# A change to a kernel

A Trainium2 kernel in raw Bass. Each change is traced through the code before it is run; then its result is given, and at the end why.

## The inputs

From the reference program:

~~~python
D_MODEL = 1024
BATCH = 1
SEQ = 512
DEPTH = 2
GRID_W = 64
CTX_LEN = 256
EPS = 1e-6
NEG_INF = -1e30
MIX_WIDTH = D_MODEL
A_GROUPS = 4
A_CHUNK = 128
A_WIDTH = MIX_WIDTH // 2
A_GDIM = A_WIDTH // A_GROUPS
B_HEADS = 8
B_WIDTH = MIX_WIDTH - A_WIDTH
B_HDIM = B_WIDTH // B_HEADS
NA_ROWS = 8
NA_COLS = 16
NA_QCB = NA_COLS
NA_KCB = 2 * NA_COLS
C_HEADS = 16
C_KV_HEADS = 4
C_HDIM = D_MODEL // C_HEADS
C_QBLOCK = 128
ROPE_THETA = 10000.0
D_FF = 2816
CONV_W = 3
N_EVEN = (DEPTH + 1) // 2
N_ODD = DEPTH // 2
IN_AB = 2 * A_WIDTH + 3 * B_WIDTH
IN_C = (C_HEADS + 2 * C_KV_HEADS) * C_HDIM
HEAD_DIM = 64
MLA_HEADS = 6
MLA_NOPE = 64
MLA_ROPE = 32
MLA_V = 64
MLA_QK = MLA_NOPE + MLA_ROPE
Q_LORA = 256
KV_LORA = 128
SWA_HEADS = 6
SWA_KV_HEADS = 2
SWA_GROUP = SWA_HEADS // SWA_KV_HEADS
WINDOW = 128
SB_HEADS = 4
BLOCK = 128
NUM_BUCKETS = 32
MAX_DISTANCE = 128
MLA_WIDTH = MLA_HEADS * MLA_V
SWA_WIDTH = SWA_HEADS * HEAD_DIM
SB_WIDTH = SB_HEADS * HEAD_DIM
def setup_inputs(seed=0):
    out = dict(first_inputs(seed))
    for name, value in second_inputs(seed + 1).items():
        if name != "x":
            out[name + "_2"] = value
    return out
def setup_inputs(seed=0):
    import zlib
    import numpy as np
    out = dict(_drawn_inputs(seed))
    spreads = {}
    factors = {'a_b_s': 2.946,
     'a_v_g': 5.291,
     'b_rpb': 5.953,
     'c_q_g': 8.0,
     'c_k_g': 8.0,
     'conv_b': 5.393,
     'q_a_norm_2': 8.0,
     'mla_q_norm_2': 8.0,
     'mla_k_norm_2': 8.0,
     'swa_q_norm_2': 7.894,
     'swa_k_norm_2': 8.0,
     'sinks_2': 200.0,
     'rel_bias_2': 2.862}
    for name, (base, spread) in spreads.items():
        noise = np.random.default_rng([zlib.crc32(name.encode()), seed]).standard_normal(out[name].shape)
        drawn = base * np.exp(spread * noise) if base else spread * noise
        out[name] = __import__('jax').numpy.asarray(drawn.astype(out[name].dtype))
    for name, factor in factors.items():
        out[name] = (out[name] * factor).astype(out[name].dtype)
    return out
~~~

## The kernel

This version passes the check below. Parts that the changes do not touch are left out, as marked.

~~~python
from contextlib import ExitStack
import numpy as np
import concourse.bass as bass
from concourse import mybir
F32 = mybir.dt.float32
F32R = mybir.dt.float32r
I32 = mybir.dt.int32
ALU = mybir.AluOpType
ACT = mybir.ActivationFunctionType
AX_X = mybir.AxisListType.X
P = 128
D = 1024
KT = D // P
TX = 512
TC = 256
T0 = TX + TC
# ... lines 17 to 19 left out
BANK = 512
CH = 1024
RAW = 6
# ... lines 23 to 29 stand in the diff
THETA = 10000.0
QC = [8 * b + i + 4 * j for b in range(2) for i in range(4) for j in range(2)]
# ... lines 32 to 38 stand in the diff
    NCOL += _k
def parts(T):
# ... lines 41 to 47 stand in the diff
        self.K, self.sem = K, K.sem
        self.base, self.c_next = dict(K.total), len(K.chunks)
        counts = self.counts()
        self.ring_before, K.ring_now = K.ring_now, None
# ... lines 52 to 56 left out
    def counts(self):
        return {}
    def at(self, name, n=0):
        return self.base.get(name, 0) + n
    def ring(self, T):
        return 3 if T == T0 else 6
    def ring_counts(self, T, n):
        self.ring_T = T
        R = self.ring(T)
        c = {f"out_free{s}": len(range(s, n, R)) for s in range(R)}
        c["out_ready"] = n
        return c
    def slot(self, T, i, n=None):
        w = 1024 if T == T0 else 512
        s = i % self.ring(T)
        return self.K.pf[:, s * w:s * w + (T if n is None else n)]
# ... lines 73 to 94 left out
    def ahead(self, sp):
        for c in range(RAW):
            load_chunk(self.K, sp, self.c_next + c)
    def sp(self, e): pass
    def pe(self, e): pass
    def act(self, e): pass
    def dve(self, e): pass
# ... lines 102 to 104 left out
def up_chunk(K, w, col, used, n=P):
# ... lines 106 to 108 left out
def load_chunk(K, sp, c, n=0, src=None):
    if c < K.loaded or c >= len(K.chunks):
        return
    K.loaded = c + 1
    own, a, b, _ = K.chunks[c]
    src = own if src is None else src
    if c >= RAW:
        sp.wait_ge(K.sem["w_lo"], c - RAW + 1 + n * LC)
    dst = K.raw[:, c % RAW, 0:a * b].rearrange("p (a b) -> p a b", a=a)
    sp.dma_start(dst, src).then_inc(K.sem[f"raw_in{c % RAW}"], 16)
def split_hi(K, act, c, n=0):
# ... lines 120 to 123 left out
    if c >= HL:
        act.wait_ge(K.sem["out_ready"], K.chunks[c - HL][3] + n * LT)
    act.activation(K.whi[:, c % HL, 0:a * b], K.raw[:, c % RAW, 0:a * b], ACT.Copy).then_inc(K.sem["w_hi"], 1)
def split_lo(K, pool, c, n=0):
# ... lines 128 to 130 left out
    pool.wait_ge(K.sem["w_hi"], c + 1 + n * LC)
    pool.tensor_tensor(K.wlo[:, c % HL, 0:a * b], K.raw[:, c % RAW, 0:a * b],
                       K.whi[:, c % HL, 0:a * b].bitcast(F32), ALU.subtract).then_inc(K.sem["w_lo"], 1)
def chunk_ops(K, pe, c, n=0):
    pe.wait_ge(K.sem["w_lo"], c + 1 + n * LC)
    _, a, b, _ = K.chunks[c]
    return [w[:, c % HL, 0:a * b].rearrange("p (a b) -> p a b", a=a) for w in (K.whi, K.wlo)]
def three(pe, out, lhs, rhs, first, last):
    (lh, ll), (rh, rl) = lhs, rhs
    pe.matmul(out, lh, rh, start=first, stop=False)
    pe.matmul(out, lh, rl, start=False, stop=False)
# ... lines 142 to 175 stand in the diff
        K = self.K
        self.settled(e)
        e.wait_ge(K.sem["rows_in"], self.at("rows_in", 16 * len(self.vectors)))
        for v in range(len(self.vectors)):
            e.activation(self.row(v), K.ada_acc[:, v, :], ACT.Silu).then_inc(self.sem["silu_ready"], 1)
# ... lines 181 to 208 stand in the diff
        self.K, self.tasks, self.t0, self.rows = K, tasks, K.ada_tasks, K.rows
# ... lines 210 to 224 stand in the diff
                     K.w_ada_rows[bass.ds((8 * t + q) * P + n * (16 * P), P), :]).then_inc(there, 16)
    def acc(self, dve, i, q, n=0):
        K, t = self.K, self.t0 + i
# ... lines 228 to 230 left out
        if c > 0:
            dve.wait_ge(K.sem["ada_used"], c + n * 16)
        if q == 0 and t > 0:
            dve.wait_ge(K.sem["ada_read"], t + n * 2)
        last = len(self.tasks[i]) - 1
        for v in range(last + 1):
            ins = dve.tensor_tensor_reduce(out=chunk if v == last else K.ada_acc[:, 0, :], in0=chunk, in1=self.rows.row(v),
                                           scale=1.0, scalar=0.0, op0=ALU.mult, op1=ALU.add,
                                           accum_out=K.ada_sum[:, 8 * v + q:8 * v + q + 1])
        ins.then_inc(K.sem["ada_used"], 1)
# ... lines 241 to 265 stand in the diff
    e.wait_ge(ph.free(T, i), ph.is_read(T, i))
    e.scalar_tensor_tensor(out=tmp, in0=tmp, scalar=-0.5 / n, in1=r, op0=ALU.mult, op1=ALU.mult).then_inc(K.sem["dve_step"], 1)
    e.wait_ge(K.sem["dve_step"], K.step())
    e.scalar_tensor_tensor(out=r, in0=tmp, scalar=1.5, in1=r, op0=ALU.add, op1=ALU.mult).then_inc(K.sem["dve_step"], 1)
    e.wait_ge(K.sem["dve_step"], K.step())
class Modulated(Phase):
# ... lines 272 to 275 left out
    def gains(self, e, s):
        K = self.K
        g, _, scale = self.pre[s]
        e.scalar_tensor_tensor(
            out=K.coef[:, 16 * s + 8:16 * s + 16], in0=K.mod[:, scale:scale + 8],
            scalar=1.0, in1=K.cols[:, g:g + 8], op0=ALU.add, op1=ALU.mult).then_inc(K.sem["dve_step"], 1)
        e.wait_ge(K.sem["dve_step"], K.step())
    def high(self, e):
        K = self.K
        for k in range(8):
            e.wait_ge(self.sem["xm_full"], self.at("xm_full", k + 1))
            for s, (a, w) in enumerate(parts(self.T)):
                shift = self.pre[s][1] + k
                ins = e.activation(K.xhi[:, k, a:a + w], self.product(k)[:, a:a + w], ACT.Identity,
                                   bias=K.mod[:, shift:shift + 1])
            ins.then_inc(self.sem["xm_hi"], 1)
    def low(self, e):
        K, T = self.K, self.T
# ... lines 294 to 312 left out
class Norm(Modulated):
    def __init__(self, K, T, post, pre):
        self.T, self.post, self.pre = T, post, pre
        self.norm_y = post is not None and post[0][0] is not None
        self.sums = self.norm_y + (pre is not None)
        super().__init__(K)
        self.y_read = K.y_read if post is not None else None
    def counts(self):
        c = self.ring_counts(self.T, self.sums)
        c.update(sq_ready=8 * self.sums, sq_used=7 * self.sums, r0_ready=self.sums)
# ... lines 323 to 327 left out
    def h_there(self, act, k):
        if self.post is not None:
            act.wait_ge(self.sem["h_ready"], self.at("h_ready", k + 1))
    def squares(self, act, n, src, ready):
        K, T = self.K, self.T
# ... lines 333 to 337 left out
        act.wait_ge(self.sem["out_ready"], self.at("out_ready", n + 1))
        act.activation(K.rstd[:, 0:T], self.slot(T, n), ACT.Abs_reciprocal_sqrt, bias=K.eps[:, 0:1]).then_inc(self.sem["r0_ready"], 1)
    def act(self, e):
        K, T = self.K, self.T
        if self.norm_y:
            self.squares(e, 0, K.y, self.y_read)
        if self.pre is not None:
            self.squares(e, self.sums - 1, K.h, self.h_there)
            self.high(e)
    def pe(self, e):
        K, T = self.K, self.T
# ... lines 349 to 356 left out
    def rsqrt(self, e, n):
        e.wait_ge(self.sem["r0_ready"], self.at("r0_ready", n + 1))
        newton(self, e, self.slot(self.T, n), self.K.rstd[:, 0:self.T], self.K.t2[:, 1, 0:self.T], self.T, n)
    def dve(self, e):
        K, T = self.K, self.T
# ... lines 362 to 369 left out
                ins.then_inc(K.sem["dve_step"], 1)
                e.wait_ge(K.sem["dve_step"], K.step())
# ... lines 372 to 380 left out
                    e.tensor_tensor(K.t2[:, k % 2, 0:T], src, K.rstd[:, 0:T], ALU.mult).then_inc(K.sem["dve_step"], 1)
                    e.wait_ge(K.sem["dve_step"], K.step())
# ... lines 383 to 388 left out
        if self.pre is not None:
            if self.post is not None:
# ... lines 391 to 396 stand in the diff
        super().__init__(K)
        self.h_done, self.ada_read, self.summed = K.h_done, K.ada_tasks, 0
        self.split_after, self.done = [], 0
        K.phases[-2].norm = self
    def counts(self):
        return dict(sq_ready=8, sq_used=8, r0_ready=1, xm_full=8, xm_hi=8, x_ready=8)
# ... lines 403 to 407 left out
    def sum(self, e, k):
        if k < 0:
            return
        if k == 0:
            e.wait_ge(self.sem["ada_read"], self.ada_read)
# ... lines 413 to 416 left out
    def pe(self, e):
        for k in range(self.summed, 8):
            self.sum(e, k)
    def squared(self, e, k):
        K = self.K
# ... lines 422 to 432 left out
        K = self.K
# ... lines 434 to 441 left out
        K = self.K
# ... lines 443 to 445 left out
        e.scalar_tensor_tensor(out=tmp, in0=self.total(), scalar=EPS, in1=r, op0=ALU.add, op1=ALU.mult).then_inc(K.sem["dve_step"], 1)
        e.wait_ge(K.sem["dve_step"], K.step())
        e.scalar_tensor_tensor(out=tmp, in0=tmp, scalar=-0.5, in1=r, op0=ALU.mult, op1=ALU.mult).then_inc(K.sem["dve_step"], 1)
        e.wait_ge(K.sem["dve_step"], K.step())
        e.scalar_tensor_tensor(out=r, in0=tmp, scalar=1.5, in1=r, op0=ALU.add, op1=ALU.mult).then_inc(K.sem["dve_step"], 1)
        e.wait_ge(K.sem["dve_step"], K.step())
        self.low(e)
class Gate:
    def __init__(self, gate, factor):
        self.gate, self.factor = gate, factor
    def begin(self, K, e):
        e.tensor_scalar(K.coef[:, 0:8], K.mod[:, self.gate:self.gate + 8], self.factor, None,
                        ALU.mult).then_inc(K.sem["dve_step"], 1)
        e.wait_ge(K.sem["dve_step"], K.step())
# ... lines 460 to 462 left out
class Proj(Phase):
    def __init__(self, K, T, w, jobs, x_wait=None, tasks=(), gate=None):
        self.T, self.x_wait, self.gate, self.norm = T, x_wait, gate, None
        self.half = T // P // 2
        self.products = []
        c = len(K.chunks)
        for job in jobs:
            col, n, tok, _ = job
            own = tuple(range(c, c + (n // P if n > P else 1)))
# ... lines 472 to 474 left out
        self.ada = Ada(K, list(tasks))
        self.c0 = len(K.chunks)
        for i, ((col, n, tok, _), t, own) in enumerate(self.products):
            if t:
                continue
            cols = list(range(col, col + n, P))
# ... lines 481 to 485 left out
    def counts(self):
        return self.ring_counts(self.T, len(self.products))
# ... lines 488 to 490 left out
    def sp(self, e):
        self.ahead(e)
        for i in range(self.n):
            load_chunk(self.K, e, self.c0 + i + HL)
            for g, q in self.rows_at(i):
                self.ada.load(e, g, q)
    def two(self, w, own, k):
        s = [c % HL for c in own]
        if len(s) == 1:
# ... lines 500 to 505 stand in the diff
        for i in range(pair):
            self.take(e, T, i)
        ws = [chunk_ops(K, e, own[0]) for _, _, own in self.products[:pair]]
        for k in range(8) if pair else ():
            self.x_wait(e, k)
            for i, (wh, wl) in enumerate(ws):
                n = self.products[i][0][1]
                for a, w in parts(T):
                    ins = three(e, self.slot(T, i)[0:n, a:a + w], (wh[:, k, :], wl[:, k, :]),
# ... lines 515 to 522 stand in the diff
                    if i == 0 and self.x_wait:
                        self.x_wait(e, k)
                    for a, w in parts(T):
                        ins = three(e, self.slot(T, i)[0:n, a:a + w], (wh[:, k, :], wl[:, k, :]),
# ... lines 527 to 536 stand in the diff
                                    (self.two(K.whi, own, k), self.two(K.wlo, own, k)), k == 0, k == 7)
            ins.then_inc(self.sem["out_ready"], 1)
            if self.norm:
                self.norm.sum(e, i - 3)
    def act(self, e):
        T = self.T
        for i, ((_, n, _, read), tok, own) in enumerate(self.products):
            if tok is None:
# ... lines 545 to 551 left out
                e.wait_ge(self.sem["out_ready"], self.at("out_ready", i + 1))
                read(e, self.slot(T, i)).then_inc(self.free(T, i), 1)
            else:
                e.wait_ge(self.sem["out_ready"], self.at("out_ready", i + 1))
# ... lines 556 to 568 left out
                e.wait_ge(self.sem["out_ready"], self.at("out_ready", m + 1))
# ... lines 570 to 573 left out
class Ffn(Phase):
    def __init__(self, K, T, w_up, w_down, a_col, g_col, conv, tasks, gate=None):
        self.gate, self.norm = gate, None
        self.T, self.w_up, self.w_down, self.a_col, self.g_col, self.conv = T, w_up, w_down, a_col, g_col, conv
        super().__init__(K)
        self.ada = Ada(K, tasks)
# ... lines 580 to 589 left out
        K.y_read = K.h_done = lambda e, k: e.wait_ge(self.free(T, self.down_tile(GRP, k)), self.is_read(T, self.down_tile(GRP, k)))
    def counts(self):
        c = self.ring_counts(self.T, 12 * GRP)
        c.update(tap=4 * GRP if self.conv is not None else 0, gate=2 * GRP, prod=2 * GRP, act_hi=2 * GRP,
                 act_lo=2 * GRP)
        return c
# ... lines 596 to 612 left out
    def run(self, e, body, mod=False):
# ... lines 614 to 633 left out
        K = self.K
# ... lines 635 to 666 left out
        K, T = self.K, self.T
# ... lines 668 to 681 left out
                                ins.then_inc(self.sem["out_ready"], 1)
# ... lines 683 to 690 left out
                    ins.then_inc(self.sem["out_ready"], 1)
# ... lines 692 to 703 left out
                    ins.then_inc(self.sem["out_ready"], 1)
# ... lines 705 to 708 left out
        K, T = self.K, self.T
# ... lines 710 to 714 left out
                    e.wait_ge(self.sem["out_ready"], self.at("out_ready", t + 1 + n * LT))
# ... lines 716 to 729 left out
                    e.wait_ge(self.sem["out_ready"], self.at("out_ready", self.down_tile(j - 1, 7) + 1 + n * LT))
# ... lines 731 to 739 left out
        K, T = self.K, self.T
# ... lines 741 to 769 left out
                e.wait_ge(self.sem["out_ready"], self.at("out_ready", t + 1 + n * LT))
# ... lines 771 to 789 left out
        ins.then_inc(self.K.sem["dve_step"], 1)
        e.wait_ge(self.K.sem["dve_step"], self.steps0 + 4 * j + q + 1 + n * 8)
    def pool(self, e):
        K, T = self.K, self.T
        def body(e, j, n):
# ... lines 795 to 803 left out
            if j > 0:
# ... lines 805 to 815 stand in the diff
        nt = T0 // P
        for t in range(nt):
            ins = e.bn_stats(K.bst[:, t * 6:t * 6 + 6], K.vtok[:, t, :])
        ins.then_inc(K.sem["dve_step"], 1)
        e.wait_ge(K.sem["dve_step"], K.step())
        for t in range(nt):
            ins = e.bn_aggr(K.bag[:, t, :], K.bst[:, t * 6:t * 6 + 6])
        ins.then_inc(self.sem["var_ready"], 1)
        e.wait_ge(self.sem["std_ready"], self.at("std_ready", 1))
        e.reciprocal(K.bag[:, :, 1], K.bag[:, :, 1]).then_inc(K.sem["dve_step"], 1)
        e.wait_ge(K.sem["dve_step"], K.step())
        for t in range(nt):
# ... lines 828 to 833 stand in the diff
            bs = K.b_s[:, g * P:(g + 1) * P].unsqueeze(1).to_broadcast([P, nt, P])
            ins = e.scalar_tensor_tensor(out=K.sT[:, g, :].rearrange("p (n i) -> p n i", n=nt), in0=src,
# ... lines 836 to 848 stand in the diff
                ins = e.matmul(self.slot(T0, g)[:, t * P:(t + 1) * P], K.vtok[:, t, g * P:(g + 1) * P],
                               K.w_s[:, g * P:(g + 1) * P], start=True, stop=True)
            ins.then_inc(self.sem["out_ready"], 1)
class Split(Phase):
    def __init__(self, K, srcs, T, ready, first=0):
        self.srcs, self.T, self.first, self.ready = srcs, T, first, ready
        super().__init__(K)
    def counts(self):
        return {"mix_hi": len(self.srcs), "mix_lo": len(self.srcs)}
    def act(self, e):
        K, T = self.K, self.T
        self.drained(e)
        e.wait_ge(self.sem[self.ready], self.at(self.ready))
        for i, src in enumerate(self.srcs):
            e.activation(K.xhi[:, self.first + i, 0:T], src, ACT.Copy).then_inc(self.sem["mix_hi"], 1)
    def pool(self, e):
        K, T = self.K, self.T
        for i, src in enumerate(self.srcs):
# ... lines 867 to 870 left out
    def __init__(self, heads, tiles, out, half=0, biased=False, diag=False, sinks=None):
        self.heads, self.tiles, self.out, self.half = heads, tiles, out, half
        self.biased, self.diag, self.sinks = biased, diag, sinks
class Bias:
    def __init__(self, n, raws, load, prepare, tile, free):
        self.n, self.raws, self.load, self.prepare, self.tile, self.free = n, raws, load, prepare, tile, free
class Attn(Phase):
    def __init__(self, K, groups, bias=None):
        self.groups, self.bias, self.pt_all = groups, bias, K.pt
# ... lines 880 to 887 left out
        self.ada_read = K.ada_tasks
# ... lines 889 to 931 left out
        K, bias = self.K, self.bias
# ... lines 933 to 935 left out
        e.wait_ge(K.sem["ada_read"], self.ada_read)
        e.wait_ge(self.sem["rpb_in"], self.at("rpb_in"))
# ... lines 938 to 947 left out
        bias = self.bias
# ... lines 949 to 957 left out
        K, n = self.K, len(self.steps)
# ... lines 959 to 1055 left out
        K, n = self.K, len(self.steps)
# ... lines 1057 to 1069 left out
                    e.tensor_reduce(m, x[:, w:], AX_X, ALU.max).then_inc(K.sem["dve_step"], 1)
                    e.wait_ge(K.sem["dve_step"], K.step())
                e.tensor_tensor_reduce(out=x[:, 0:w], in0=x[:, 0:w], in1=bias, scale=1.0, scalar=first, op0=ALU.add,
                                       op1=ALU.max, accum_out=m).then_inc(K.sem["dve_step"], 1)
                e.wait_ge(K.sem["dve_step"], K.step())
# ... lines 1075 to 1078 left out
                e.tensor_tensor(d, d, K.causal[:, :], ALU.add).then_inc(K.sem["dve_step"], 1)
                e.wait_ge(K.sem["dve_step"], K.step())
# ... lines 1081 to 1085 left out
                e.tensor_tensor(total, total, self.stat(3, s, j), ALU.add).then_inc(K.sem["dve_step"], 1)
                e.wait_ge(K.sem["dve_step"], K.step())
# ... lines 1088 to 1120 left out
    def counts(self):
        c = self.ring_counts(self.T, len(self.order))
        n = len(self.tiles)
        c.update(sq_ready=n, r0_ready=n, qn_ready=n, qc_ready=sum(t["rope"] is not None for t in self.tiles))
        return c
    def sp(self, e):
        for i in range(len(self.chunks)):
            load_chunk(self.K, e, self.c0 + i)
# ... lines 1129 to 1237 left out
    def __init__(self, K, groups):
        self.groups = groups
        super().__init__(K)
    def counts(self):
        c = self.ring_counts(TX, len(self.groups))
        c.update(sq_ready=sum(len(g[0]) for g in self.groups), sq_used=sum(len(g[0]) - 1 for g in self.groups),
                 r0_ready=len(self.groups), gn_ready=len(self.groups))
        return c
# ... lines 1246 to 1282 left out
    def __init__(self, K):
        self.pos, self.rtmp = K.pos_i, K.rtmp
        super().__init__(K)
    def counts(self):
        return {"ang_ready": 2, "cs_ready": 2}
# ... lines 1288 to 1323 left out
    def act(self, e):
        K = self.K
        e.wait_ge(self.sem["ang_ready"], self.at("ang_ready", 2))
        for t in (K.cosT, K.sinT):
            e.activation(t, t, ACT.Sin).then_inc(self.sem["cs_ready"], 1)
class BiasTable(Phase):
    def __init__(self, K, heads, tables):
        self.pos, self.heads, self.tables = K.pos_i, heads, tables
        super().__init__(K)
    def counts(self):
        return {"bias_ready": 1}
# ... lines 1335 to 1381 left out
    def __init__(self, K, heads, tables):
        self.heads, self.tables = heads, tables
        super().__init__(K)
    def counts(self):
        return {"bias_kept": 16 * len(self.heads)}
# ... lines 1387 to 1393 left out
class Stick(Phase):
    WIDTH = [(4 - kt) * P for kt in range(4)]
    PLACE = [0, 512, 896, 1152]
    def __init__(self, K, heads):
        self.heads, self.pairs = heads, len(heads) // 2
        super().__init__(K)
    def counts(self):
        n, np_ = 8 * self.pairs, self.pairs
        return dict(z_ready=n, st_abs=2 * n, st_e=n, st_nl=n, a_ready=n, lg_ready=n, st_exp=n,
                    so_ready=np_, st_done=np_)
# ... lines 1404 to 1416 left out
    def sp(self, e):
        self.ahead(e)
# ... lines 1419 to 1424 stand in the diff
                e.wait_ge(self.sem["st_nl"], self.at("st_nl", 2 * i - 2))
# ... lines 1426 to 1517 left out
class MlaValues(Phase):
    def __init__(self, K, uq, ukv):
        self.uq, self.ukv = uq, ukv
        super().__init__(K)
    def counts(self):
        return dict(self.ring_counts(TX, 4), mw_in=32)
    def sp(self, e):
        K = self.K
        self.ahead(e)
        e.wait_ge(self.sem["st_done"], self.at("st_done"))
        e.dma_start(K.wuq, self.uq.rearrange("(k p) n -> p k n", p=P)).then_inc(K.sem["mw_in"], 16)
        e.dma_start(K.wukv, self.ukv).then_inc(K.sem["mw_in"], 16)
    def pe(self, e):
# ... lines 1531 to 1533 left out
        for t in range(4):
# ... lines 1535 to 1537 left out
            e.matmul(out, K.ckv[:, 0, t * P:(t + 1) * P], rhs, start=True, stop=True).then_inc(self.sem["out_ready"], 1)
    def act(self, e):
        K = self.K
        for t in range(4):
            e.wait_ge(self.sem["out_ready"], self.at("out_ready", t + 1))
# ... lines 1543 to 1549 stand in the diff
        + [f"raw_in{i}" for i in range(RAW)] + [f"out_free{i}" for i in range(6)]
        + [f"first_rows{i}" for i in range(FIRST)]
# ... lines 1552 to 1554 left out
def tokens_to(dst, col, func=ACT.Copy):
    return lambda e, src, t: e.activation(dst[:, t:t + src.shape[1], col:col + src.shape[2]], src, func)
class Keep:
    def step(self):
        self.steps += 1
        return self.steps
def build(nc, io, out, stop=None):
# ... lines 1562 to 1568 stand in the diff
            return to.enter_context(nc.sbuf_tensor("s_" + name, shape, dt))
        K.sem = {n: ctx.enter_context(nc.semaphore(n)) for n in SEMS}
# ... lines 1571 to 1603 left out
        with ExitStack() as ffn:
            K.y = sb("y", [P, KT, T0], to=ffn)
            K.ahi = sb("ahi", [P, 2, 2, T0], F32R, to=ffn)
# ... lines 1607 to 1614 stand in the diff
                    (K.small[:, 0:192], io["rel_bias"].to_broadcast([P, 192])), (K.posq_i, io["pos_q"]),
                    (sinks, io["sinks"].to_broadcast([P, 12]))]
# ... lines 1617 to 1619 left out
        K.pt = at(4 * n, n)
# ... lines 1621 to 1627 stand in the diff
        ebuf = [x[:, 896 * i:896 * i + 896] for x in (acc_flat, raw_flat) for i in range(2)]
        K.b_posf, K.pos_i = acc_flat[:, 896:1408], acc_flat[:, 1408:1920].bitcast(I32)
        b_acc = [K.ada_raw[:, 0, h * TX:(h + 1) * TX] for h in range(2)]
        K.rpb_rows = nc.dram_tensor("rpb_rows", [120, GRID, P], F32).ap()
        K.bias_dram = nc.dram_tensor("bias_table", [6, P, 512], F32).ap()
        ng = lambda l, i: COLS["norm_g"] + 8 * (4 * l + i)
# ... lines 1634 to 1636 left out
        def proj(T, w, jobs, wait=None, cls=Proj, **kw):
            ph = cls(K, T, w, jobs, **kw)
            if wait:
                ph.x_wait = lambda e, k: wait(ph, e, k)
            return ph
        def w_out(T, w, wait, gate=None):
            ph = proj(T, w, [(m * P, P, False, copy_to(K.y[:, m, 0:T])) for m in range(8)], wait, gate=gate)
# ... lines 1644 to 1668 stand in the diff
            dst = ebuf[h % 4].rearrange("p (j k) -> p j k", j=14)
# ... lines 1670 to 1680 left out
        def own(t, h, n):
            return lambda kt: t[:, kt, h * n:h * n + n]
        groups = []
# ... lines 1684 to 1843 left out
class Load(Phase):
    def __init__(self, K, what):
        self.what, self.tasks = what, K.ada_tasks
        super().__init__(K)
    def counts(self):
        return {"table_in": 16 * len(self.what)}
    def sp(self, e):
# ... lines 1851 to 1853 left out
        e.wait_ge(self.K.sem["ada_read"], self.tasks)
        for dst, src in self.what:
# ... lines 1856 to 1862 stand in the diff
        self.c0 = len(K.chunks)
        for g in range(4):
            up_chunk(K, w, g * P, self.base["out_ready"] + g + 1)
    def counts(self):
        c = self.ring_counts(T0, 4)
        c["ya_done"] = 4
        return c
    def sp(self, e):
        for g in range(4):
            load_chunk(self.K, e, self.c0 + g)
    def pe(self, e):
        K = self.K
        for g in range(4):
# ... lines 1876 to 1881 left out
            ins.then_inc(self.sem["out_ready"], 1)
# ... lines 1883 to 1890 left out
    def dve(self, e):
        K = self.K
        for g in range(4):
            e.wait_ge(self.free(T0, g), self.is_read(T0, g))
            e.tensor_tensor(K.sT[:, g, :], K.sT[:, g, :], K.t1[:, g % 2, :], ALU.mult).then_inc(self.sem["ya_done"], 1)
# ... lines 1896 to 1899 left out
    def __init__(self, K, out, T):
        self.out_ap, self.T, self.h_done = out, T, K.h_done
        super().__init__(K)
# ... lines 1903 to 1932 left out
def lay_out(a):
    f = np.float32
    def col(v):
        return np.ascontiguousarray(v.reshape(-1, P).T)
# ... lines 1937 to 1944 left out
    groups = lambda w, n: w.reshape(D, n, D).transpose(1, 2, 0)
# ... lines 1946 to 1950 left out
    freq = np.zeros((P, 1), f)
# ... lines 1952 to 1958 stand in the diff
        swk=np.concatenate([two(a["swa_k_norm_2"][l]) for l in range(2)], 1),
        mq=np.concatenate([pad(a["mla_q_norm_2"][l]) for l in range(2)], 1),
        mk=np.concatenate([pad(a["mla_k_norm_2"][l]) for l in range(2)], 1),
        q_a=col(a["q_a_norm_2"].reshape(-1)), kv_a=col(a["kv_a_norm_2"].reshape(-1)),
        out_norm=col(on.reshape(-1)), conv=np.concatenate(conv, 1), freq=freq)
# ... lines 1964 to 1970 stand in the diff
    i = np.arange(P)
# ... lines 1972 to 1985 left out
    io = dict(
        xT=a["x"][0].T, ctxT=a["ctx"][0].T, cols=cols, w_ada=w_ada, w_in_ab=a["w_in_ab"][0], w_out_ab=a["w_out_ab"][0],
        w_up=a["w_up"], w_down=a["w_down"], w_s=a["a_w_s"][0].transpose(2, 0, 1).reshape(P, 512),
        b_s=a["a_b_s"][0].reshape(1, 512), rpb=rpb,
        ident=np.eye(P, dtype=f), ones=np.ones((P, P), f), mean_d=np.full((P, P), 1 / D, f),
        causal=np.where(i[None] > i[:, None], f(NEG), f(0)), eps=np.full((P, 1), EPS, f),
# ... lines 1992 to 1995 left out
        pos_q=a["positions_2"].reshape(4, P).T, sinks=a["sinks_2"].reshape(1, 12),
# ... lines 1997 to 2003 stand in the diff
    from concourse.bass_utils import run_bass_kernel_spmd
    nc = bacc.Bacc("TRN2", target_bir_lowering=False, num_devices=1, dynamic_dma_scratch_size=1024)
    arrays = lay_out({name: np.asarray(value) for name, value in inputs.items()})
    io = {name: nc.dram_tensor(name, a.shape, mybir.dt.from_np(a.dtype), kind="ExternalInput").ap()
# ... lines 2008 to 2012 left out
~~~

## The check

Each version is built for the chip and then run in the instruction-level simulator with its race detector on. The run must end, and the outputs must be finite and agree with the reference within bounds. A version can fail by a data race, a semaphore race, a deadlock, NaN or inf, wrong values, a read of memory that it has not written, or a refusal by the build. The simulator fills memory that was never written with NaN and refuses most reads of bytes that still belong to an earlier tile.

## Change 1, to the kernel above

~~~diff
--- before.py
+++ after.py
@@ -23,7 +23,7 @@
 HL = 3
 EPS = 1e-6
 EARLY = 2
-FIRST = 6
+FIRST = 12
 LOOPS = True
 NEG = -1e30
 GRID = 64
@@ -32,7 +32,7 @@
 QS = [i + 3 * j for i in range(3) for j in range(2)]
 COLS = {}
 NCOL = 0
-for _n, _k in (("norm_g", 64), ("norm_g_2", 48), ("b_ada", 96), ("b_mod", 144),
+for _n, _k in (("c", 16), ("norm_g", 64), ("norm_g_2", 48), ("b_ada", 96), ("b_mod", 144),
                ("a_v_g", 4), ("qg", 1), ("kg", 1), ("swq", 2), ("swk", 2), ("mq", 2), ("mk", 2), ("q_a", 4),
                ("kv_a", 2), ("out_norm", 16), ("conv", 2 * 44 * 4), ("freq", 1), ("half", 1)):
     COLS[_n] = NCOL
@@ -41,7 +41,7 @@
     return [(0, TX)] if T == TX else [(0, TX), (TX, TC)]
 EXTRA_SEMS = ["qn_ready", "qc_ready", "gn_ready", "ang_ready", "cs_ready", "bias_ready", "bias_kept", "z_ready",
               "st_abs", "st_e", "st_nl", "a_ready", "lg_ready", "st_exp", "so_ready", "st_done", "mw_in", "rpb_in",
-              "first_in", "st_used", "table_in"]
+              "st_used", "table_in"]
 AREA = 4 * 4 * T0 + 3072
 class Phase:
     def __init__(self, K):
@@ -142,34 +142,34 @@
     return pe.matmul(out, ll, rh, start=False, stop=last)
 class Start(Phase):
     def counts(self):
-        return {"const_in": 16 * (len(self.K.consts) + 2), "rpb_in": 16, "first_in": 32}
+        return {"x_in": 32, "cols_in": 16, "early_in": 16 * len(self.K.early), "first_silu": 1}
     def sp(self, e):
         K = self.K
-        e.dma_start(K.cols[:, :], K.io["cols"]).then_inc(K.sem["first_in"], 16)
-        e.dma_start(K.ones[:, :], K.io["ones"]).then_inc(K.sem["first_in"], 16)
+        e.dma_start(K.cols[:, :], K.io["cols"]).then_inc(K.sem["cols_in"], 16)
+        e.dma_start(K.h[:, :, 0:TX], K.io["xT"].rearrange("(k p) t -> p k t", p=P)).then_inc(K.sem["x_in"], 16)
+        e.dma_start(K.h[:, :, TX:T0], K.io["ctxT"].rearrange("(k p) t -> p k t", p=P)).then_inc(K.sem["x_in"], 16)
     def act(self, e):
         K = self.K
-        xT, cT = K.io["xT"], K.io["ctxT"]
-        e.dma_start(K.h[:, :, 0:TX], xT.rearrange("(k p) t -> p k t", p=P)).then_inc(K.sem["const_in"], 16)
-        e.dma_start(K.h[:, :, TX:T0], cT.rearrange("(k p) t -> p k t", p=P)).then_inc(K.sem["const_in"], 16)
-        for dst, src in K.consts:
-            e.dma_start(dst, src).then_inc(K.sem["const_in"], 16)
-        e.dma_start(K.rpb_rows, K.io["rpb"].unsqueeze(1).to_broadcast([120, GRID, P])).then_inc(K.sem["rpb_in"], 16)
+        for dst, src in K.early:
+            e.dma_start(dst, src).then_inc(K.sem["early_in"], 16)
+        e.wait_ge(K.sem["cols_in"], 16)
+        e.activation(K.ada_sum[:, :], K.cols[:, COLS["c"]:COLS["c"] + 16], ACT.Silu).then_inc(K.sem["first_silu"], 1)
+        e.wait_ge(K.sem["early_in"], 16 * len(K.early))
     def dve(self, e):
-        e.wait_ge(self.K.sem["first_in"], 32)
+        e.wait_ge(self.K.sem["cols_in"], 16)
+        e.wait_ge(self.K.sem["early_in"], 16 * len(self.K.early))
     def pe(self, e):
-        e.wait_ge(self.K.sem["first_in"], 32)
+        e.wait_ge(self.K.sem["early_in"], 16 * len(self.K.early))
 class SiluRows(Phase):
-    def __init__(self, K, vectors, start=False):
-        self.vectors, self.start = vectors, start
+    def __init__(self, K, vectors):
+        self.vectors = vectors
         super().__init__(K)
     def counts(self):
         return {"rows_in": 16 * len(self.vectors), "silu_ready": len(self.vectors)}
     def sp(self, e):
         K = self.K
-        if not self.start:
-            self.ahead(e)
-            e.wait_ge(self.sem["bias_ready"], self.at("bias_ready"))
+        self.ahead(e)
+        e.wait_ge(self.sem["bias_ready"], self.at("bias_ready"))
         for v, c in enumerate(self.vectors):
             e.dma_start(K.ada_acc[:, v, :], K.io["c_rows"][c:c + 1, :].to_broadcast([P, D])).then_inc(K.sem["rows_in"], 16)
     def act(self, e):
@@ -181,28 +181,31 @@
     def row(self, v):
         if v == 0:
             return self.K.pf[:, 6 * BANK:8 * BANK]
-        return self.K.pf[:, 4 * BANK:6 * BANK] if self.start else self.K.ada_acc[:, 1, :]
+        return self.K.ada_acc[:, 1, :]
     def dve(self, e):
         e.wait_ge(self.sem["silu_ready"], self.at("silu_ready", len(self.vectors)))
 class Begun(Phase):
+    def counts(self):
+        return {"const_in": 16 * len(self.K.consts), "rpb_in": 16}
     def loaded(self, e):
-        e.wait_ge(self.K.sem["const_in"], 16 * (len(self.K.consts) + 2))
+        e.wait_ge(self.K.sem["const_in"], 16 * len(self.K.consts))
+    def sp(self, e):
+        K = self.K
+        self.ahead(e)
+        e.dma_start(K.rpb_rows, K.io["rpb"].unsqueeze(1).to_broadcast([120, GRID, P])).then_inc(K.sem["rpb_in"], 16)
     def act(self, e):
-        self.loaded(e)
         for c in range(HL):
             split_hi(self.K, e, c)
     def pool(self, e):
-        self.loaded(e)
         for c in range(HL):
             split_lo(self.K, e, c)
+        self.loaded(e)
     def dve(self, e):
-        self.loaded(e)
         for name, n, scale in (("qg", 1, 0.125), ("swq", 2, 0.125), ("mq", 2, 96 ** -0.5)):
             gain = self.K.cols[:, COLS[name]:COLS[name] + n]
             ins = e.tensor_scalar(gain, gain, scale, None, ALU.mult)
         ins.then_inc(self.K.sem["dve_step"], 1)
         e.wait_ge(self.K.sem["dve_step"], self.K.step())
-    def pe(self, e):
         self.loaded(e)
 class Ada:
     def __init__(self, K, tasks):
@@ -210,15 +213,12 @@
         K.ada_tasks += len(tasks)
     def place(self, c):
         K = self.K
-        if c < 8 * EARLY:
-            return K.ada_first[:, c % FIRST, :], K.sem[f"first_rows{c % FIRST}"], 16 * (c // FIRST + 1)
-        return K.ada_raw[:, c % 2, :], K.sem[f"ada_in{c % 2}"], 16 * ((c - 8 * EARLY) // 2 + 1)
+        return K.ada_raw[:, c % 2, :], K.sem[f"ada_in{c % 2}"], 16 * (c // 2 + 1)
     def load(self, sp, i, q, n=0):
         K, t = self.K, self.t0 + i
         c = 8 * t + q
-        places = FIRST if c < 8 * EARLY else 2
-        if c >= places:
-            sp.wait_ge(K.sem["ada_used"], c - places + 1 + n * 16)
+        if c >= 2:
+            sp.wait_ge(K.sem["ada_used"], c - 1 + n * 16)
         dst, there, _ = self.place(c)
         sp.dma_start(dst, K.io["w_ada"][t + 2 * n, q * P:(q + 1) * P, :]
                      if isinstance(n, int) else
@@ -241,25 +241,11 @@
     def finish(self, dve, i, n=0):
         K, t = self.K, self.t0 + i
         dve.wait_ge(K.sem["ada_used"], 8 * (t + 1) + n * 16)
-        b = COLS["b_ada"] + 8 * t
+        b = COLS["b_ada"] + 8 * (t + EARLY)
         for v, dst in enumerate(self.tasks[i]):
             ins = dve.tensor_tensor(K.mod[:, bass.ds(dst + n * 16, 8)], K.ada_sum[:, v * 8:v * 8 + 8],
                                     K.cols[:, bass.ds(b + n * 16, 8)], ALU.add)
         ins.then_inc(K.sem["ada_read"], 1)
-class AdaOnly(Phase):
-    def __init__(self, K, tasks):
-        super().__init__(K)
-        self.ada = Ada(K, tasks)
-    def sp(self, e):
-        for i in range(len(self.ada.tasks)):
-            for q in range(8):
-                self.ada.load(e, i, q)
-            self.ahead(e)
-    def dve(self, e):
-        for i in range(len(self.ada.tasks)):
-            for q in range(8):
-                self.ada.acc(e, i, q)
-            self.ada.finish(e, i)
 def newton(ph, e, total, r, tmp, T, i, n=1):
     K = ph.K
     e.scalar_tensor_tensor(out=tmp, in0=total, scalar=n * EPS, in1=r, op0=ALU.add, op1=ALU.mult).then_inc(ph.free(T, i), 1)
@@ -391,6 +377,69 @@
                 e.wait_ge(self.sem["h_ready"], self.at("h_ready", 8))
             self.rsqrt(e, self.sums - 1)
             self.low(e)
+class FirstNorm(Norm):
+    def __init__(self, K, T, pre, tasks):
+        self.tasks = tasks
+        super().__init__(K, T, None, pre)
+    def counts(self):
+        n = len(self.tasks)
+        c = super().counts()
+        c.update(first_used=8 * n, first_row=n, first_col=n)
+        return c
+    def sp(self, e):
+        K = self.K
+        for c in range(8 * len(self.tasks)):
+            if c >= FIRST:
+                e.wait_ge(self.sem["first_used"], c - FIRST + 1)
+            t, k = divmod(c, 8)
+            e.dma_start(K.ada_first[:, c % FIRST, :], K.io["w_first"][k * P:(k + 1) * P, t * D:(t + 1) * D]).then_inc(
+                K.sem[f"first_rows{c % FIRST}"], 16)
+    def rows(self, t):
+        return self.K.pf[0:2, (2 + 2 * t) * BANK:(4 + 2 * t) * BANK]
+    def columns(self, t):
+        return self.K.pf[:, 6 * BANK + 16 * t:6 * BANK + 16 * t + 16]
+    def pe(self, e):
+        K = self.K
+        super().pe(e)
+        e.wait_ge(K.sem["first_silu"], 1)
+        for c in range(8 * len(self.tasks)):
+            t, k = divmod(c, 8)
+            e.wait_ge(K.sem[f"first_rows{c % FIRST}"], 16 * (c // FIRST + 1))
+            for a in range(0, D, BANK):
+                ins = e.matmul(self.rows(t)[:, a:a + BANK], K.ada_sum[:, 2 * k:2 * k + 2],
+                               K.ada_first[:, c % FIRST, a:a + BANK], start=(k == 0), stop=(k == 7))
+            ins.then_inc(self.sem["first_used"], 1)
+        for t in range(len(self.tasks)):
+            e.wait_ge(self.sem["first_row"], t + 1)
+            for m in range(8):
+                ins = e.matmul(self.columns(t)[:, 2 * m:2 * m + 2], K.ada_raw[0:2, t, m * P:(m + 1) * P], K.ident[0:2, 0:2],
+                               start=True, stop=True)
+            ins.then_inc(self.sem["first_col"], 1)
+    def h_there(self, act, k):
+        act.wait_ge(self.K.sem["x_in"], 32)
+    def act(self, e):
+        K = self.K
+        self.squares(e, 0, K.h, self.h_there)
+        for dst, src in K.consts:
+            e.dma_start(dst, src).then_inc(K.sem["const_in"], 16)
+        for t in range(len(self.tasks)):
+            e.wait_ge(self.sem["first_used"], 8 * t + 8)
+            e.activation(K.ada_raw[0:2, t, :], self.rows(t), ACT.Copy).then_inc(self.sem["first_row"], 1)
+        self.high(e)
+    def dve(self, e):
+        K = self.K
+        e.wait_ge(K.sem["x_in"], 32)
+        self.rsqrt(e, 0)
+        for t, dst in enumerate(self.tasks):
+            e.wait_ge(self.sem["first_col"], t + 1)
+            b = COLS["b_ada"] + 8 * t
+            for v in range(2):
+                ins = e.tensor_tensor(K.mod[:, dst[v]:dst[v] + 8], self.columns(t)[:, v::2], K.cols[:, b:b + 8], ALU.add)
+            ins.then_inc(K.sem["dve_step"], 1)
+            e.wait_ge(K.sem["dve_step"], K.step())
+        for s in range(2):
+            self.gains(e, s)
+        self.low(e)
 class PreNorm(Modulated):
     def __init__(self, K, pre):
         self.T, self.pre = TX, [pre]
@@ -500,6 +549,19 @@
             return w[:, s[0], k * P:(k + 1) * P].unsqueeze(1).to_broadcast([P, 2, P])
         step = abs(s[1] - s[0])
         return w[:, min(s):min(s) + step + 1:step, k * P:(k + 1) * P]
+    def tok_out(self, i, t):
+        return self.slot(self.T, i)[:, t * 2 * P:(t + 1) * 2 * P].rearrange("p (j c) -> p j c", j=2)
+    def first_wave(self, e):
+        K = self.K
+        own = self.products[0][2]
+        e.wait_ge(K.sem["w_lo"], own[-1] + 1)
+        for k in range(8):
+            self.x_wait(e, k)
+            for i in range(2):
+                for t in (0, 2):
+                    q = (self.products[i][1] + t) * P
+                    three(e, self.tok_out(i, t), (K.xhi[:, k, q:q + P], K.xlo[:, k, q:q + P]),
+                          (self.two(K.whi, own, k), self.two(K.wlo, own, k)), k == 0, k == 7)
     def pe(self, e):
         K, T = self.K, self.T
         pair = 2 if self.x_wait and all(tok is None for _, tok, _ in self.products[:2]) else 0
@@ -515,8 +577,14 @@
                                 (K.xhi[:, k, a:a + w], K.xlo[:, k, a:a + w]), k == 0, k == 7)
                 if k == 7:
                     ins.then_inc(self.sem["out_ready"], 1)
+        early = 2 if self.x_wait and self.products[0][1] is not None and T == T0 else 0
+        for i in range(early):
+            self.take(e, T, i)
+        if early:
+            self.first_wave(e)
         for i, ((_, n, _, _), tok, own) in list(enumerate(self.products))[pair:]:
-            self.take(e, T, i)
+            if i >= early:
+                self.take(e, T, i)
             if tok is None:
                 wh, wl = chunk_ops(K, e, own[0])
                 for k in range(8):
@@ -527,10 +595,10 @@
                                     (K.xhi[:, k, a:a + w], K.xlo[:, k, a:a + w]), k == 0, k == 7)
             else:
                 e.wait_ge(K.sem["w_lo"], own[-1] + 1)
-                for t in range(self.half):
-                    out = self.slot(T, i)[:, t * 2 * P:(t + 1) * 2 * P].rearrange("p (j c) -> p j c", j=2)
+                for t in range(self.half) if i >= early else (1,):
+                    out = self.tok_out(i, t)
                     for k in range(8):
-                        if i == 0 and t == 0 and self.x_wait:
+                        if i == 0 and t == 0 and not early and self.x_wait:
                             self.x_wait(e, k)
                         q = (tok + t) * P
                         ins = three(e, out, (K.xhi[:, k, q:q + P], K.xlo[:, k, q:q + P]),
@@ -805,11 +873,9 @@
                 for q in range(2):
                     split_lo(K, e, self.down_chunk_of(j, q) + HL, n)
         self.run(e, body)
-class Gmlp(Phase):
-    def counts(self):
-        c = self.ring_counts(T0, 4)
-        c.update(var_ready=1, std_ready=1, v_ready=1)
-        return c
+class GmlpNorm(Phase):
+    def counts(self):
+        return dict(var_ready=1, std_ready=1, v_ready=1)
     def dve(self, e):
         K = self.K
         self.drained(e)
@@ -828,6 +894,16 @@
             ins = e.tensor_scalar(K.vtok[:, t, :], K.vtok[:, t, :], K.bag[:, t, 0:1], K.bag[:, t, 1:2],
                                   ALU.subtract, ALU.mult)
         ins.then_inc(self.sem["v_ready"], 1)
+    def act(self, e):
+        K = self.K
+        e.wait_ge(self.sem["var_ready"], self.at("var_ready", 1))
+        e.activation(K.bag[:, :, 1], K.bag[:, :, 1], ACT.Sqrt, bias=K.eps[:, 0:1]).then_inc(self.sem["std_ready"], 1)
+class GmlpMix(Phase):
+    def counts(self):
+        return self.ring_counts(T0, 4)
+    def dve(self, e):
+        K = self.K
+        nt = T0 // P
         for g in range(4):
             e.wait_ge(self.sem["out_ready"], self.at("out_ready", g + 1))
             src = self.slot(T0, g).rearrange("p (n i) -> p n i", n=nt)
@@ -836,13 +912,10 @@
                                          scalar=K.cols[:, COLS["a_v_g"] + g:COLS["a_v_g"] + g + 1], in1=bs,
                                          op0=ALU.mult, op1=ALU.add)
             ins.then_inc(self.free(T0, g), 1)
-    def act(self, e):
-        K = self.K
-        e.wait_ge(self.sem["var_ready"], self.at("var_ready", 1))
-        e.activation(K.bag[:, :, 1], K.bag[:, :, 1], ACT.Sqrt, bias=K.eps[:, 0:1]).then_inc(self.sem["std_ready"], 1)
     def pe(self, e):
         K = self.K
-        e.wait_ge(self.sem["v_ready"], self.at("v_ready", 1))
+        e.wait_ge(K.sem["const_in"], 16 * len(K.consts))
+        e.wait_ge(self.sem["v_ready"], self.at("v_ready"))
         for g in range(4):
             self.take(e, T0, g)
             for t in range(T0 // P):
@@ -1419,6 +1492,7 @@
     def pe(self, e):
         K = self.K
         self.drained(e)
+        e.wait_ge(self.sem["table_in"], self.at("table_in"))
         def logits(p, kt):
             i = 4 * p + kt
             if i >= 2:
@@ -1543,7 +1617,7 @@
             e.activation(K.va[:, t, :], self.slot(TX, t)[:, 0:384], ACT.Copy).then_inc(self.free(TX, t), 1)
 L0X, L0C, L1X, L1C, M2 = 0, 96, 48, 144, (192, 264)
 NMOD = 336
-SEMS = (["const_in", "silu_ready", "rows_in", "w_hi", "w_lo", "out_ready", "dve_step", "ada_used", "ada_read",
+SEMS = (["const_in", "x_in", "cols_in", "early_in", "first_silu", "first_used", "first_row", "first_col", "silu_ready", "rows_in", "w_hi", "w_lo", "out_ready", "dve_step", "ada_used", "ada_read",
          "sq_ready", "sq_used", "r0_ready", "h_ready", "xm_full", "xm_hi", "x_ready", "tap", "gate", "prod",
          "act_hi", "act_lo", "var_ready", "std_ready", "v_ready", "mix_hi", "mix_lo", "s_ready", "nm_ready",
          "p_exp", "p_ready", "t_ready", "t_copied", "pv_ready", "e_ready", "s_shared", "o_hi", "o_done", "ya_done", "stored"]
@@ -1562,7 +1636,7 @@
     K = Keep()
     K.nc, K.io, K.total, K.phases, K.chunks, K.ada_tasks, K.steps = nc, io, {}, [], [], 0, 0
     K.loaded = 0
-    K.ring_now = None
+    K.ring_now = K.rows = None
     K.w_ada_rows = io["w_ada"].rearrange("g r n -> (g r) n")
     with ExitStack() as ctx:
         def sb(name, shape, dt=F32, to=ctx):
@@ -1607,8 +1681,8 @@
             K.alo = sb("alo", [P, 2, 2, T0], F32R, to=ffn)
         area = sb("area", [P, AREA])
         at = lambda a, n, **kw: area[:, a:a + n]
-        K.consts = [(K.ident[:, :], io["ident"]),
-                    (K.mean_d[:, :], io["mean_d"]), (K.causal[:, :], io["causal"]), (K.eps[:, :], io["eps"]),
+        K.early = [(K.mean_d[:, :], io["mean_d"]), (K.eps[:, :], io["eps"]), (K.ident[:, :], io["ident"])]
+        K.consts = [(K.causal[:, :], io["causal"]), (K.ones[:, :], io["ones"]),
                     (K.wmask[:, :], io["wmask"]), (K.rot64[:, :], io["rot64"]), (K.ones64[:, :], io["ones64"]),
                     (K.rot96[:, :], io["rot96"]), (K.above[:, :], io["above"]),
                     (K.after[:, :], io["after"]), (K.before[:, :], io["before"]),
@@ -1621,7 +1695,7 @@
         K.vtok = at(n, n).rearrange("p (t c) -> p t c", t=6)
         qT = at(2 * n, n).rearrange("p (g t) -> p g t", g=4)
         kT = at(3 * n, n).rearrange("p (g t) -> p g t", g=4)
-        K.w_s, K.b_s = at(2 * n, 512), at(2 * n + 512, 512)
+        K.w_s, K.b_s = at(4 * n + 1024, 512), at(4 * n + 1536, 512)
         K.consts += [(K.w_s, io["w_s"]), (K.b_s, io["b_s"].to_broadcast([P, 512]))]
         acc_flat = K.ada_acc[:, :, :].rearrange("p a n -> p (a n)")
         raw_flat = K.ada_raw[:, :, :].rearrange("p a n -> p (a n)")
@@ -1644,25 +1718,24 @@
             K.y_read = K.h_done = lambda e, k: e.wait_ge(ph.free(T, k), ph.is_read(T, k))
         Start(K)
         mods = [(L0X + 8 * g, L0C + 8 * g) if g < 8 else (L0X + 8 * g,) for g in range(12)]
-        K.rows = SiluRows(K, (0, 1), start=True)
         K.ada_first = at(0, FIRST * D).rearrange("p (a n) -> p a n", a=FIRST)
-        AdaOnly(K, mods[0:EARLY])
+        FirstNorm(K, T0, [(ng(0, 0), L0X, L0X + 8), (ng(0, 0), L0C, L0C + 8)], mods[0:EARLY])
         Begun(K)
         Load(K, [(K.pos_i, io["pos"].to_broadcast([P, TX]))])
-        Norm(K, T0, None, [(ng(0, 0), L0X, L0X + 8), (ng(0, 0), L0C, L0C + 8)])
         w_in = io["w_in_ab"]
         proj(T0, w_in, [(512 + g * 256, 256, True, tokens_to(K.vtok, g * 256, ACT.Gelu_apprx_tanh)) for g in range(2)],
              x_ready)
         first_table = [at(4 * n, TX)]
         BiasTable(K, [0], first_table)
-        Gmlp(K)
-        U(K, w_in)
         BiasKeep(K, [0], first_table)
+        GmlpNorm(K)
+        K.rows = SiluRows(K, (0, 1))
         jobs = [(1024 + g * P, P, False, copy_to(qT[:, g, :], scale=0.125)) for g in range(4)]
         jobs += [(1536 + g * P, P, False, copy_to(kT[:, g, :])) for g in range(4)]
-        jobs += [(2048 + g * 256, 256, True, tokens_to(K.vtok, g * 256)) for g in range(2)]
-        K.rows = SiluRows(K, (0, 1))
         proj(T0, w_in, jobs, tasks=mods[EARLY:5])
+        GmlpMix(K)
+        U(K, w_in)
+        proj(T0, w_in, [(2048 + g * 256, 256, True, tokens_to(K.vtok, g * 256)) for g in range(2)])
         Split(K, [K.sT[:, g, :] for g in range(4)], T0, "ya_done")
         rpb = K.rpb_rows
         def na_load(h):
@@ -1856,7 +1929,7 @@
             e.dma_start(dst, src).then_inc(self.K.sem["table_in"], 16)
     def _wait(self, e):
         e.wait_ge(self.sem["table_in"], self.at("table_in", 16 * len(self.what)))
-    dve = pool = pe = _wait
+    dve = pool = _wait
 class U(Phase):
     def __init__(self, K, w):
         super().__init__(K)
@@ -1952,7 +2025,7 @@
     freq[64:80, 0] = freq[80:96, 0] = f(THETA) ** (-np.arange(16, dtype=f) / 16)
     two = lambda v: pad(np.concatenate([v, v]))
     parts_ = dict(
-        norm_g=col(a["norm_g"].reshape(-1)),
+        c=np.stack([col(a["c"][0]), col(a["c_ctx"])], 2).reshape(P, 16), norm_g=col(a["norm_g"].reshape(-1)),
         norm_g_2=col(a["norm_g_2"].reshape(-1)), b_ada=col(a["b_ada"].reshape(-1)), b_mod=col(a["b_mod_2"].reshape(-1)),
         a_v_g=col(a["a_v_g"][0]), qg=two(a["c_q_g"][0]), kg=two(a["c_k_g"][0]),
         swq=np.concatenate([two(a["swa_q_norm_2"][l]) for l in range(2)], 1),
@@ -1964,7 +2037,7 @@
     cols = np.zeros((P, NCOL), f)
     for n, v in parts_.items():
         cols[:, COLS[n]:COLS[n] + v.shape[1]] = v
-    w_ada = np.concatenate([groups(a["w_ada"][0], 6), groups(a["w_ada"][1], 6), groups(a["w_mod_2"][0], 9),
+    w_ada = np.concatenate([groups(a["w_ada"][0], 6)[EARLY:], groups(a["w_ada"][1], 6), groups(a["w_mod_2"][0], 9),
                             groups(a["w_mod_2"][1], 9)], 0)
     rpb = np.zeros((120, P), f)
     rpb[:, 48:79] = a["b_rpb"][0].reshape(120, 31)
@@ -1997,7 +2070,7 @@
         w_qkv_c=heads_in(a["w_qkv_c"][0], QC, 0, 1), w_out_c=heads_in(a["w_out_c"][0], QC, 0, 0),
         w_in2=heads_in(a["w_in_2"], QS, 416, 2), w_out2=heads_in(a["w_out_2"], QS, 384, 1),
         w_gu1=a["w_ffn1_gu_2"], w_dn1=a["w_ffn1_down_2"], w_gu2=a["w_ffn2_gu_2"], w_dn2=a["w_ffn2_down_2"],
-        uq=a["w_uq_2"], ukv=a["w_ukv_2"], c_rows=np.stack([a["c"][0], a["c_ctx"], a["c_2"][0]]))
+        uq=a["w_uq_2"], ukv=a["w_ukv_2"], w_first=a["w_ada"][0][:, 0:EARLY * D], c_rows=np.stack([a["c"][0], a["c_ctx"], a["c_2"][0]]))
     return {n: np.ascontiguousarray(v) for n, v in io.items()}
 def kernel(**inputs):
     import concourse.bacc as bacc
~~~

### Trace

1. Hunks in order.
 - FIRST goes 6→12, and "c" (16 columns) enters COLS.
 - Start is rewritten with x_in, cols_in, early_in and first_silu.
 - SiluRows loses its start mode.
 - Begun takes the raw loads, `rpb_rows` and the const wait.
 - Ada drops its first 16 rows, and its bias index becomes `t + EARLY`.
 - AdaOnly goes. FirstNorm comes: `ada_first`, PSUM banks 2-5 (`rows`) and bank 6 (`columns`), first_used, first_row, first_col.
 - Proj gains `first_wave`.
 - Gmlp splits into GmlpNorm and GmlpMix.
 - Stick.pe waits on table_in, and Load.pe loses that wait.
 - `K.w_s` and `K.b_s` move to 4n+1024 and 4n+1536.
 - Phases are reordered, and `w_first` is added.

2. Start. Are all operands written before their reads? ACT waits cols_in 16, then writes `ada_sum` (16 columns) by Silu. `c` is stacked so that column 2k+v is row block k of vector v. PE waits first_silu before using `ada_sum[:, 2k:2k+2]`. `mean_d`, `eps` and `ident` are in `K.early`, awaited by ACT, DVE and PE. ACT and DVE each wait x_in 32 before reading `K.h`. Closed.

3. `ada_first` = at(0, 12288), and AREA is 12288+3072 = 15360. With n = 4·768 = 3072, it ends exactly at 4n. The moved `w_s` spans 13312..13823 and `b_s` 13824..14335, inside the area and outside `ada_first`. `first_table` is 12288..12799. No overlap is printed. `K.rtmp`'s place is left out.

4. Row loads. c=0..11 load without waiting. c=12 waits first_used 1, and c=15 waits first_used 4. Slot 0 carries c=0 (16) and c=12 (32). PE waits `16 * (c // FIRST + 1)`, which is 16 then 32. The second increment is issued only after PE consumed the first, so no wait is met by a foreign increment. PE runs all 16 chunks without needing a reader, so the SP loop cannot lock.

5. Row matmul: K=128, M=2, N=512, one bank per half. `rows(0)` is banks 2,3 and `rows(1)` banks 4,5. ACT copies `rows(0)` after first_used 8 while PE fills banks 4,5: different banks. The norm's total sits in slot 0, banks 0,1. These are clean.

6. Column matmul: lhsT `ada_raw[0:2, t, m*P:(m+1)*P]`, rhs `ident[0:2, 0:2]`, output [128,2] in `columns(t)[:, 2*m:2*m+2]`. Each start clears bits, not data, and nothing accumulates here, so values survive. `[:, v::2]` gathers eight m values for vector v. The arithmetic is right.

7. Which bank do `columns` use? `6 * BANK + 16 * t`: t=0 is 3072..3087, t=1 is 3088..3103. Both are bank 6 and all four quadrants. PE raises first_col to 1 after t=0, then waits only `first_row` ≥ 2 before writing `columns(1)`. DVE passes first_col 1 and reads `columns(0)`. Does anything order that read against the t=1 writes? first_row 2 comes from ACT after first_used 16, and PE had already issued all 16 chunks before `columns(0)`. ACT's second copy does not wait for DVE. The dve_step increment after the read is not awaited by PE. Nothing orders them.

8. The bytes are disjoint, so does it matter? The Trainium skill's PSUM page says that TensorE writing and VectorE reading one bank × quadrant at once is a collision even at disjoint columns, and that guarding must be by bank. Timing: ACT's second copy covers 1024 elements on two partitions, while PE does eight tiny matmuls for t=0. The two finish near each other, so the t=1 matmuls fall about where DVE reads. The suspicion stands.

9. `first_wave`. `half` is 768/128/2 = 3. Slots are two banks. t=0 uses 0..255 (bank one) and t=2 uses 512..767 (bank two), so the interleaved accumulation groups lie in different banks. Then `(1,)` fills 256..511 after t=0 is complete, so its start clears bits that are no longer needed. out_ready is raised once per product, after t=1. Slot 1's old user, `rows(0)`, was read before first_row 2, which PE awaited. Clean.

10. `ada_raw` is also `b_acc`. Could DVE or Pool write it while PE still reads? Pool first needs w_hi. ACT gives that in Begun after `high`, which needs xm_full, which DVE produces after first_col 2. Ordered.

11. Ada. t now starts at 0 with group 2: `groups(...)[EARLY:]`, and bias `8 * (t + EARLY)` matches. c=0,1 load without waiting, but SP passed SiluRows' bias_ready wait first. DVE's overwrite of `ada_sum` follows first_col 2, hence PE's reads. Counts agree.

12. Const waits. Begun's pe wait is removed, and PE next waits const_in in GmlpMix. Between them PE runs Proj, whose printed lines use only x and weights. DVE and Pool still run `loaded`. ACT's later const uses are mostly in left-out lines. The removed Load.pe wait has a replacement in Stick; other PE readers are unseen.

13. Reordering. `vtok` stays intact through the q/k projection, which writes 2n..4n. GmlpMix reads it after v_ready, and the third Proj overwrites it only after a later out_ready on the in-order PE. `w_s` no longer lies in `qT`. SP's `ahead` in BiasKeep reaches chunk 9 and needs w_lo 4, which the first projection's own chunks supply. No cycle is seen.

14. Weighing. Data flow, counts and deadlock checks hold on the printed lines. The one fault is bank 6: `columns(1)` written by PE beside DVE's read of `columns(0)`, with no wait between them. It depends on bank-level detection, since the bytes do not overlap, so a pass remains well possible. The likeliest failure is a PSUM bank conflict in FirstNorm.

Verdict before the run: it fails with a data race (chance of passing: 47 in 100).

### Result

The version failed with a data race.

~~~text
PsumBankConflict: PSUM bank conflict (core 0): DVE READ(psum) and the earlier PE WRITE(psum) both use PSUM bank 6, partitions 0-31, and nothing orders them: the earlier instruction is PE instruction #64 and engine DVE is only synchronized with PE instructions through #56.
Prior Instruction I-2088 :  PE Matmult out=[dt.float32@psum_set+3102:[[4096, 128], [1, 2]]] in=[dt.float32@s_ident_set:[[128, 2], [1, 2]], dt.float32@s_ada_raw_set+1920:[[2048, 2], [1, 128]]] start_tensor_calc=True stop_tensor_calc=True tile_size=(32, 128) tile_position=(0, 0)  update:S[first_col]++1
Current Instruction I-18186 : DVE TensorTensor wait:S[first_col]>=1 out=[dt.float32@s_mod_set:[[336, 128], [1, 8]]] in=[dt.float32@psum_set+3072:[[4096, 128], [2, 8]], dt.float32@s_cols_set+128:[[758, 128], [1, 8]]] op=AluOpType.add 
~~~

## Trying a fix

Step 7 found this. PE's write at 3102 is `columns(1)`, m=7; DVE's read from 3072 is `columns(0)`. Waiting for first_col 1 covers PE only through #56, not #64. Both use bank 6. A bank per task separates them without a wait.

~~~diff
--- before.py
+++ after.py
@@ -398,5 +398,5 @@
         return self.K.pf[0:2, (2 + 2 * t) * BANK:(4 + 2 * t) * BANK]
     def columns(self, t):
-        return self.K.pf[:, 6 * BANK + 16 * t:6 * BANK + 16 * t + 16]
+        return self.K.pf[:, (6 + t) * BANK:(6 + t) * BANK + 16]
     def pe(self, e):
         K = self.K
~~~

`columns(0)` stays in bank 6 and `columns(1)` moves to bank 7, the last of the eight; `EARLY` is 2, so no third is needed. The norm total and both `rows` keep to banks 0-5, and `row(0)` is written only after DVE's reads. No count changes. The remaining risk is a later fault that this one hid: the moved `K.w_s`, or a constant whose PE wait was removed. Chance of passing: 72 in 100.

The patched version passed the check.

The run confirms that giving `columns(1)` its own bank removes the conflict, and no second fault showed; the patched version was not run on a chip. This cures the fault: PE writes bank 7 while DVE may still read bank 6, and DVE enters bank 7 only after `first_col` 2. No wait is added, so PE and DVE may still overlap, and nothing of the change is given up. The printed lines show no other place to mend.

## Why change 1 failed

The deciding rule is the Trainium skill's PSUM page: a TensorE write and a VectorE read in one bank × quadrant must be kept apart even at disjoint columns. Before the change no PE write stood here: `AdaOnly` had DVE form the sums in `K.ada_sum` and add the bias into `K.mod`, all on one engine.

By that page, overlap on a chip raises `PSUM_COLLISION` and can return wrong data to the reader. Whether the two meet depends on timing.

The trace in hindsight. The forecast was right. Step 7 decided it, and step 8 named the bank rule; its timing estimate, "finish near each other", is a guess that the result does not settle.

Step 1 is false where it says Begun "takes" the "const wait": Begun already had `self.loaded(e)` on four engines, and the change leaves it on Pool and DVE. Step 3 is false where it says "No overlap is printed": `K.pt = at(4 * n, n)` is printed and, with the step's n of 3072, spans 12288..15359, so it holds the new places of `w_s` and `b_s` and also `first_table`. The step does not check that these uses are apart in time; the patched version, which keeps the same places, passed.

That pass fits steps 4, 9 and 13, which found no race or cycle in the row loads, `first_wave` and the reordering. Steps 3 and 12 left `K.rtmp` and unseen PE and ACT const readers open; the simulator pass shows no fault there.

To carry over. When PE leaves results for VectorE or ScalarE side by side in one PSUM bank × quadrant, check that PE's next write there and the read of the previous piece are ordered, one way or the other, or give the pieces separate banks. Disjoint columns do not separate a TensorE write from another engine's access in the same bank × quadrant.
